# A change to a kernel

A Trainium2 kernel in Tile. Each change is traced through the code before it is run; then its result is given, and at the end why.

## The inputs

From the reference program:

~~~python
D_MODEL = 1024
BATCH = 1
SEQ = 512
DEPTH = 1
HEAD_DIM = 64
N_Q_HEADS = 8
N_KV_HEADS = 2
Q_GROUP = N_Q_HEADS // N_KV_HEADS
ATTN_WIDTH = N_Q_HEADS * HEAD_DIM
KV_WIDTH = N_KV_HEADS * HEAD_DIM
WINDOW = 128
ATTN_BLOCK = 128
ROPE_DIM = HEAD_DIM // 4
ROPE_THETA = 500000.0
N_G_HEADS = 8
G_HEAD_DIM = 64
GMLP_WIDTH = N_G_HEADS * G_HEAD_DIM
CHUNK = 128
MIX_WIDTH = ATTN_WIDTH + GMLP_WIDTH
IN_WIDTH = ATTN_WIDTH + 2 * KV_WIDTH + 2 * GMLP_WIDTH
SPLITS = (ATTN_WIDTH, ATTN_WIDTH + KV_WIDTH, ATTN_WIDTH + 2 * KV_WIDTH,
          ATTN_WIDTH + 2 * KV_WIDTH + GMLP_WIDTH)
N_EXPERTS = 32
TOP_K = 4
D_EXPERT = D_MODEL
SWIGLU_LIMIT = 7.0
SWIGLU_ALPHA = 1.702
EXPERT_BLOCK = 256
LN_EPS = 1e-5
DEEPNORM_ALPHA = (2.0 * DEPTH) ** 0.25
DEEPNORM_BETA = (8.0 * DEPTH) ** -0.25
kernel_name = "hybrid_swa_sink_gmlp_moe_deepnorm"
_first_inputs = setup_inputs
_narrow_inputs = setup_inputs
~~~

The reference program's inputs, by name, type and shape:

~~~text
x: float32 [1, 512, 1024]
positions: int32 [1, 512]
ln_in_g: float32 [1024]
ln_in_b: float32 [1024]
w_in: float32 [1, 1024, 1792]
b_in: float32 [1, 1792]
sinks: float32 [1, 8]
gn_g: float32 [1, 64]
gn_b: float32 [1, 64]
w_s: float32 [1, 8, 128, 128]
b_s: float32 [1, 8, 128]
w_out: float32 [1, 1024, 1024]
b_out: float32 [1, 1024]
ln1_g: float32 [1, 1024]
ln1_b: float32 [1, 1024]
w_router: float32 [1, 1024, 32]
b_router: float32 [1, 32]
w_gate_up: float32 [1, 32, 1024, 2048]
b_gate_up: float32 [1, 32, 2048]
w_down: float32 [1, 32, 1024, 1024]
b_down: float32 [1, 32, 1024]
ln2_g: float32 [1, 1024]
ln2_b: float32 [1, 1024]
~~~

## The kernel

This version passes the check below. Parts that the changes do not touch are left out, as marked.

~~~python
import math
from contextlib import ExitStack, contextmanager
import numpy as np
import concourse.bass as bass
import concourse.tile as tile
from concourse import mybir
from concourse._compat import with_exitstack
from concourse.masks import make_identity
F32 = mybir.dt.float32
F32R = mybir.dt.float32r
BF = mybir.dt.bfloat16
I32 = mybir.dt.int32
# ... lines 13 to 17 left out
PSUM = bass.MemoryType.PSUM
P = 128
D = 1024
S = 512
T = S // P
KT = D // P
HD = 64
NQ = 8
NKV = 2
E = 32
# ... lines 28 to 35 left out
NSPLIT = 6
# ... lines 37 to 57 left out
PLAN = "L SS SS X SS SS X SS SS " + "L " * 13 + "SS SS"
@with_exitstack
def kernel_body(ctx: ExitStack, tc: tile.TileContext, x, pos, gb_in, w_in, b_in, sinks,
                      gn_g, gn_b, w_sT, b_sT, w_out, b_out, ln1_g, ln1_b, w_router, b_router,
                      w_gu, b_gu, w_dn, b_dn, ln2_g, ln2_b, out, plan=PLAN):
    nc = tc.nc
    def rows(ap, n):
        return bass.AP(tensor=ap.tensor, offset=ap.offset, ap=[[0, P], [1, n]])
    const = ctx.enter_context(tc.tile_pool(name="const", bufs=1))
    ring = ctx.enter_context(tc.tile_pool(name="ring", bufs=NRING_A, reuse_waits="tile"))
    split = ctx.enter_context(tc.tile_pool(name="split", bufs=NSPLIT))
    dram = ctx.enter_context(tc.tile_pool(name="dram", bufs=1, space=bass.MemoryType.DRAM))
    h1d = dram.tile([S, D], F32, name="h1d")
    keep = ctx.enter_context(tc.tile_pool(name="keep", bufs=1))
# ... lines 72 to 84 left out
    def ring_tile(shape):
        if len(rings) == 1:
            return ring.tile(shape, F32, name="raw")
        i = turn[0]
        turn[0] = (i + 1) % (NRING_A + NRING_B)
        return rings[0 if i < NRING_A else 1][0].tile(shape, F32, name="raw")
    def load_w(src):
        raw = ring_tile([P, 4, 512])
        nc.sync.dma_start(out=raw, in_=src)
        return raw
# ... lines 95 to 106 left out
    def split_half(src, eng=None):
        hi = split.tile([P, 2, 512], F32R, name="hi")
        lo = split.tile([P, 2, 512], F32R, name="lo")
        nc.scalar.copy(out=hi, in_=src)
# ... lines 111 to 113 left out
        eng.tensor_sub(lo, src, hi)
        return hi, lo
    class Stream:
        def __init__(self):
            self.raw, self.parts, self.taken, self.done = [], {}, 0, 0
        def add(self, raw):
            self.raw.append(raw)
        def ahead(self, eng=None):
            raw = self.raw[self.done // 2]
            self.parts[self.done] = split_half(raw[:, 2 * (self.done % 2):2 * (self.done % 2) + 2], eng)
            self.done += 1
        def take(self, look=LOOK, eng=None):
            q = self.taken
            self.taken += 1
            while self.done <= q + look and self.done < 2 * len(self.raw):
                self.ahead(eng)
            return self.parts.pop(q)
    stream = Stream()
    def neg_rsqrt(pool, dst, src, shape, scale, tag, vec=None):
        w = pool.tile([P, 3] + shape, F32, name=tag, bufs=2)
        a, y, z = w[:, 0], w[:, 1], w[:, 2]
        vec = vec or nc.vector
        vec.tensor_scalar(a, src, scale / 2, EPS / 2, op0=OP.mult, op1=OP.add)
        vec.tensor_scalar(y.bitcast(I32), a.bitcast(I32), -0.5, SEED, op0=OP.mult, op1=OP.add)
        for it in range(3):
            if shape == [1]:
                vec.tensor_scalar(z, y, y, a, op0=OP.mult, op1=OP.mult)
            else:
                vec.tensor_mul(z, y, y)
                vec.tensor_mul(z, z, a)
            if shape == [1]:
                vec.tensor_scalar(dst if it == 2 else y, z, 1.5, y, op0=OP.subtract, op1=OP.mult)
            else:
                vec.scalar_tensor_tensor(dst if it == 2 else y, z, 1.5, y, op0=OP.subtract, op1=OP.mult)
    def finish(pool, mv, n):
        rb = pool.tile([P, 2, n], F32, name="rb%d" % n, bufs=2)
        neg_rsqrt(pool, rb[:, 0], mv[:, :, 1], [n], 1.0, "nr%d" % n)
# ... lines 151 to 156 stand in the diff
    with ExitStack() as pc:
        def rpool(stack, name, bufs):
            return stack.enter_context(tc.tile_pool(name=name, bufs=bufs, side="right", reuse_waits="tile"))
        pw = rpool(pc, "pw", 1)
        wk = rpool(pc, "wk", 2)
        pi = pc.enter_context(ExitStack())
        pin = rpool(pi, "pin", 1)
        p0 = pi.enter_context(ExitStack())
        pst = rpool(p0, "pst", 1)
        xs = x.rearrange("o (t p) d -> p (o t) d", p=P)
        win = w_in.rearrange("o (k p) e -> p (o k) e", p=P)
        gbt = pst.tile([16, P], F32, name="gbt")
        post = pst.tile([P, T], I32, name="post")
        nc.sync.dma_start(out=hn[:, 0], in_=xs[:, 0])
        nc.scalar.dma_start(out=gbt, in_=gb_in)
        nc.scalar.dma_start(out=post, in_=pos)
        raws = [load_w(win[:, 0:4, 0:512])]
        nc.sync.dma_start(out=hn[:, 1], in_=xs[:, 1])
        raws.append(load_w(win[:, 4:8, 0:512]))
        for t in (2, 3):
            nc.sync.dma_start(out=hn[:, t], in_=xs[:, t])
# ... lines 178 to 193 left out
        raw_kv = ring.tile([P, 4, 512], F32, name="raw")
        nc.sync.dma_start(out=raw_kv.rearrange("p a b -> p (a b)").rearrange("p (k n) -> p k n", n=256),
                          in_=win[:, :, 512:768])
        raws.append(raw_kv)
        bin_t = pin.tile([P, 768], F32, name="bin")
        nc.sync.dma_start(out=bin_t, in_=rows(b_in, 768))
        bg_raw = pst.tile([33, D], F32, name="bgr")
        nc.gpsimd.memset(bg_raw, 0.0)
        for p in (0, 32):
            nc.sync.dma_start(out=bg_raw[p:p + 1], in_=bass.AP(tensor=b_in.tensor, offset=b_in.offset + 768,
                                                              ap=[[0, 1], [1, D]]))
# ... lines 205 to 209 left out
        for dst, src in ((sink_t, rows(sinks, NQ)), (bst, b_sT), (gng, rows(gn_g, HD)), (gnb, rows(gn_b, HD)), (wst, w_sT)):
            nc.sync.dma_start(out=dst, in_=src)
        for c in (1280, 768):
            raws += [load_w(win[:, 0:4, c:c + 512]), load_w(win[:, 4:8, c:c + 512])]
        bo = pin.tile([P, D], F32, name="bo")
        nc.sync.dma_start(out=bo, in_=rows(b_out, D))
        wov = w_out.rearrange("o (k p) e -> p (o k) e", p=P)
        gbb = ring_tile([P, 4, 512]).rearrange("p a b -> p (a b)").rearrange("p (a d) -> p a d", d=D)
        for j in range(2):
            nc.sync.dma_start(out=gbb[:, j], in_=bass.AP(tensor=gb_in.tensor, offset=gb_in.offset + j * D,
                                                         ap=[[0, P], [1, D]]))
        for c in (0, 512):
            raws += [load_w(wov[:, 0:4, c:c + 512]), load_w(wov[:, 4:8, c:c + 512])]
        for raw in raws:
            stream.add(raw)
# ... lines 225 to 228 left out
        tT = pw.tile([P, 2, KT, S], F32R, name="tT")
# ... lines 230 to 239 left out
        def bn(t, j):
            if t not in st:
                st[t] = wk.tile([P, 2, 6], F32, name="st%d" % t, bufs=1)
            nc.vector.bn_stats(st[t][:, j], hn[:, t, j * 512:(j + 1) * 512])
        def norm_in(ts):
            mv = wk.tile([P, len(ts), 2], F32, name="mv%d" % len(ts))
            for j, t in enumerate(ts):
                nc.vector.bn_aggr(mv[:, j], st[t])
            r, b = finish(wk, mv, len(ts))
            for j, t in enumerate(ts):
                nc.vector.tensor_scalar(hn[:, t], hn[:, t], r[:, j:j + 1], b[:, j:j + 1], op0=OP.mult, op1=OP.add)
        def turn_in(ts, q, eng):
# ... lines 252 to 256 left out
            for i in range(kn):
                for j, t in enumerate(ts):
                    k = q * kn + i
                    nc.tensor.transpose(pt[:, (i * n + j) * P:(i * n + j + 1) * P], hn[:, t, k * P:(k + 1) * P], ident)
            for i in range(kn):
                k = q * kn + i
                o = pt[:, i * n * P:(i + 1) * n * P]
                if eng == "v":
                    nc.vector.tensor_scalar(hf[:, i], o, gb[:, 0, k:k + 1], gb[:, 1, k:k + 1], op0=OP.mult, op1=OP.add)
# ... lines 266 to 270 left out
        accq = [ps_one() for _ in range(T)]
# ... lines 272 to 285 left out
        def rotary():
# ... lines 287 to 299 left out
            def rnd(dst, src, scale):
                v.tensor_scalar(dst, src, scale, MAGIC, op0=OP.mult, op1=OP.add)
                v.tensor_scalar(dst, dst, -MAGIC, None, op0=OP.add)
# ... lines 303 to 323 left out
            v.tensor_scalar(trm[:, 1], trm[:, 0], math.pi / 2, None, op0=OP.add)
# ... lines 325 to 328 left out
        with in_order():
# ... lines 330 to 334 left out
            wq.append(stream.take(0, nc.vector))
            wq.append(stream.take(0, nc.gpsimd))
# ... lines 337 to 344 left out
            wq.append(stream.take(0, nc.gpsimd))
            wq.append(stream.take(0, nc.gpsimd))
# ... lines 347 to 356 left out
            wkv.append(stream.take(0, nc.gpsimd))
            wkv.append(stream.take(0, nc.gpsimd))
            for _ in rot:
# ... lines 360 to 375 left out
            bg = pin.tile([33, D], F32R, name="bg")
# ... lines 377 to 388 left out
        kT = att.tile([P, NKV, 2, S], F32R, name="kT")
# ... lines 390 to 406 left out
        def gating():
            for c, dst in ((512, gv), (0, gu)):
                acc = [ps_one() for _ in range(T)]
                for q in range(4):
                    hi, lo = stream.take(3, nc.gpsimd)
# ... lines 412 to 420 left out
            acc = [ps_one() for _ in range(T)]
            parts = [stream.take(1 - q, nc.gpsimd) for q in range(2)]
# ... lines 423 to 431 left out
        def spatial(g):
# ... lines 433 to 436 left out
            for j in range(4):
                h = 4 * g + j
                gs = gu[:, :, h * HD:(h + 1) * HD]
                nc.vector.scalar_tensor_tensor(gs, pmv[j], bst[:, h:h + 1], gs, op0=OP.add, op1=OP.mult)
        def turn_out(t, k0):
            src = gu if k0 else qk
            pt = ps_m()
            for k in range(4):
                nc.tensor.transpose(pt[:, k * P:(k + 1) * P], src[:, t, k * P:(k + 1) * P], ident)
# ... lines 446 to 453 left out
        def run(n):
            for _ in range(n):
# ... lines 456 to 484 left out
        A = {}
        empty = [att.tile([P, 4, P], F32, name="sb", bufs=2) for _ in range(2)]
        for sb in empty:
            nc.gpsimd.memset(sb, NEG)
        def scores(n, g):
# ... lines 490 to 500 left out
            A[n, g] = sp, sb
        def largest(n, g):
            sp, sb = A[n, g]
# ... lines 504 to 506 left out
            nc.vector.reduce_max(sm[:, 0], sb, axis=AX.X)
# ... lines 508 to 510 left out
            A[n, g] = sb, sm
        def exps(n, g):
            sb, sm = A[n, g]
# ... lines 514 to 517 left out
        def turn_p(n, g):
            sb, sm = A[n, g]
# ... lines 520 to 531 left out
            A[n, g] = pcur, pprv, sm
        def values(n, g):
            pcur, pprv, sm = A[n, g]
# ... lines 535 to 541 left out
            A[n, g] = po, sm
        def weighted(n, g):
            po, sm = A.pop((n, g))
# ... lines 545 to 547 left out
        def gate_norm():
            gm = pin.tile([P, 2, T, NQ], F32, name="gm")
            sq = [gu[:, t:t + 2].rearrange("p t (h d) -> p t h d", d=HD) for t in (0, 2)]
            sh = [P, 2, NQ, HD]
            for t in (0, 2):
                nc.vector.reduce_sum(gm[:, 0, t:t + 2], gvh[:, t:t + 2], axis=AX.X)
                nc.vector.tensor_scalar(gm[:, 0, t:t + 2], gm[:, 0, t:t + 2], 1.0 / HD, None, op0=OP.mult)
                nc.gpsimd.tensor_tensor(gvh[:, t:t + 2], gvh[:, t:t + 2],
                                        gm[:, 0, t:t + 2, :, None].to_broadcast(sh), op=OP.subtract)
# ... lines 557 to 560 left out
            for t in (0, 2):
                nc.vector.reduce_sum(gm[:, 1, t:t + 2], sq[t // 2], axis=AX.X)
            yield
            neg_rsqrt(pin, gm[:, 0], gm[:, 1], [T, NQ], 1.0 / HD, "nr8")
            for t in (0, 2):
                gt = gvh[:, t:t + 2]
                eng = nc.gpsimd if t == 0 else nc.vector
                eng.tensor_tensor(gt, gt, gm[:, 0, t:t + 2, :, None].to_broadcast(sh), op=OP.mult)
# ... lines 569 to 571 left out
        def residual_in():
# ... lines 573 to 575 left out
            for t in range(T):
                nc.gpsimd.tensor_mul(hn[:, t], hn[:, t], gbb[:, 0])
                nc.gpsimd.tensor_add(hn[:, t], hn[:, t], gbb[:, 1])
# ... lines 579 to 581 left out
        def slot(i):
            a, b = ((divmod(j, 2)) if 0 <= j < 2 * T else None for j in (i, i - 1))
# ... lines 584 to 607 left out
        with in_order():
# ... lines 609 to 611 left out
            for q in range(4):
                for t in (2, 3):
                    query(t, q)
                if q:
                    stream.ahead(nc.gpsimd)
# ... lines 617 to 637 left out
            for i in range(2 * T + 1):
# ... lines 639 to 641 left out
                elif i in (3, 5):
                    next(gn)
                elif i > 5:
# ... lines 645 to 655 left out
            for _ in res:
# ... lines 657 to 661 left out
        rings.append((ring_b, NRING_B))
        wk2 = rpool(pc, "wk2", 2)
        l1 = [wk2.tile([P, D], F32, name="bc") for _ in range(2)]
        nc.sync.dma_start(out=l1[0], in_=rows(ln1_g, D))
        nc.sync.dma_start(out=l1[1], in_=rows(ln1_b, D))
        nc.scalar.activation(l1[0], l1[0], AF.Copy, scale=-1.0)
        wr = wk2.tile([P, KT, E], F32, name="wr", bufs=1)
        nc.sync.dma_start(out=wr, in_=w_router.rearrange("o (k p) e -> p (o k) e", p=P))
        lb = wk2.tile([KT, P], F32, name="lb", bufs=1)
        nc.sync.dma_start(out=lb, in_=ln1_b.rearrange("o (k p) -> (o k) p", p=P))
        brt = wk2.tile([P, E], F32, name="brt", bufs=1)
        nc.sync.dma_start(out=brt, in_=rows(b_router, E))
        wrh = wk2.tile([P, KT, 2, E], F32R, name="wrh", bufs=1)
# ... lines 675 to 687 left out
        itok = rt.tile([P, S], F32, name="itok")
        iota(itok, S)
        oneb = rt.tile([P, P], BF, name="oneb")
        nc.gpsimd.memset(oneb, 1.0)
        before = rt.tile([P, P], BF, name="before")
# ... lines 693 to 698 left out
        nc.vector.tensor_scalar(base, ie, -1.0, float(E - 1), op0=OP.mult, op1=OP.add)
# ... lines 700 to 704 left out
            nc.vector.tensor_add(tmpc[:, 0:1], tmpc[:, 0:1], tmpc[:, 3:4])
        nc.vector.tensor_scalar(tmpc[:, 1:2], tmpc[:, 0:1], 0.0, 1.0e6 - (E - 1), op0=OP.is_equal, op1=OP.mult)
        nc.vector.tensor_scalar(tmpc[:, 2:3], tmpc[:, 0:1], -1.0, float(E - 1), op0=OP.mult, op1=OP.add)
        nc.vector.tensor_add(tmpc[:, 2:3], tmpc[:, 2:3], tmpc[:, 1:2])
        zro = rt.tile([P, E], F32, name="zro")
        nc.gpsimd.memset(zro, 0.0)
        aux = rt.tile([P, T, E, 4], F32R, name="aux")
        aux0 = rt.tile([P, T, 4], F32R, name="aux0")
        tok = rt.tile([P, T, 2], F32R, name="tok")
        for t in range(T):
            nc.vector.tensor_copy(aux[:, t, :, 3], zro)
            nc.vector.tensor_scalar(aux[:, t, :, 0], zro, prow, float(t * P), op0=OP.add, op1=OP.add)
            nc.vector.tensor_copy(aux0[:, t, 3:4], zro[:, 0:1])
            nc.vector.tensor_scalar(tok[:, t], zro[:, 0:2], prow, float(t * P), op0=OP.add, op1=OP.add)
            nc.vector.tensor_scalar(aux0[:, t, 0:1], zro[:, 0:1], prow, float(t * P), op0=OP.add, op1=OP.add)
        two = wk2.tile([2 * E, E], F32, name="two", bufs=1)
# ... lines 721 to 727 stand in the diff
        G = keep.tile([P, T, E], F32, name="G")
        M2 = rt.tile([P, T, 4, E], BF, name="M2")
        M2f = rt.tile([P, T, E], F32, name="M2f")
        def hidden():
            return wk2.tile([P, KT, 2, P], F32R, name="hT", bufs=1)
        def router_bias():
            pt = ps_m()
            nc.tensor.transpose(pt[:, 0:KT], lb, ident[0:KT, 0:KT])
            lbT = wk2.tile([P, KT], F32, name="lbT", bufs=1)
            nc.vector.tensor_copy(lbT, pt[:, 0:KT])
            yield
            pt = ps_m()
            for k in range(KT):
                nc.tensor.matmul(pt[0:1, 0:E], lhsT=lbT[:, k:k + 1], rhs=wr[:, k], start=k == 0, stop=k == KT - 1)
            row = wk2.tile([1, E], F32, name="row", bufs=1)
            nc.vector.tensor_copy(row, pt[0:1, 0:E])
# ... lines 744 to 748 left out
        Q, L = {}, {}
        def second(t, ks):
            if t not in L:
                L[t] = ps_one() if t else ps_pair("accD")[:, 0]
            for k in ks:
                hi, lo = sp2[2 + k // 2]
                three(L[t], t, k, hi[:, k % 2], lo[:, k % 2], k == 0, k == KT - 1)
        def add(t, c):
            if t not in Q:
                Q[t] = wk2.tile([P, 4], F32, name="q1")
            h = hn[:, t, c * 512:(c + 1) * 512]
            a = L[t] if c else first[0][t]
            nc.vector.scalar_tensor_tensor(h, a, 1.0, h, op0=OP.mult, op1=OP.add, accum_out=Q[t][:, c:c + 1])
        def center(t):
            q = Q[t]
# ... lines 764 to 770 stand in the diff
            neg_rsqrt(wk, q[:, 3:4], q[:, 3:4], [1], 1.0 / D, "nr1", nc.gpsimd if t < T - 1 else nc.vector)
        def turn_h(t):
            hT = L[t, "h"] = hidden()
            for c in range(2):
                pt = ps_m()
                for j in range(4):
                    k = c * 4 + j
                    nc.tensor.transpose(pt[:, j * P:(j + 1) * P], L[t, "g"][:, k * P:(k + 1) * P], ident)
                pv = pt.rearrange("p (k q) -> p k q", k=4)
                ks = slice(c * 4, c * 4 + 4)
                nc.scalar.copy(out=hT[:, ks, 0], in_=pv)
                nc.vector.tensor_sub(hT[:, ks, 1], pv, hT[:, ks, 0])
        def logits(t):
            hT, pl = L[t, "h"], L[t]
            for k in range(KT):
                nc.tensor.matmul(pl[0:2 * E, 0:2 * P], lhsT=wrh[:, k].rearrange("p a e -> p (a e)"), rhs=hT[:, k],
                                 start=k == 0, stop=k == KT - 1)
            lt = wk.tile([2 * E, 2 * P], F32, name="lt")
            nc.scalar.copy(out=lt, in_=pl[0:2 * E, 0:2 * P])
            L[t, "t"] = lt
        def gather_logits(t):
            lt = L[t, "t"]
            pl = L[t, "l"] = ps_m()
            for j in range(2):
                nc.tensor.matmul(pl[:, 0:E], lhsT=lt[:, j * P:(j + 1) * P], rhs=two, start=j == 0, stop=j == 1)
        def scaled(t):
            r, g = Q[t][:, 3:4], L[t, "g"]
            if t < T - 1:
                nc.scalar.activation(hn[:, t], g, AF.Copy, scale=r)
                nc.gpsimd.tensor_add(hn[:, t], hn[:, t], l1[1])
            else:
# ... lines 802 to 808 stand in the diff
            m8 = wk.tile([P, 8], F32, name="m8")
            i8 = wk.tile([P, 8], U32, name="i8")
            tk = rt.tile([P, 4, 4], F32, name="tk%d" % (t % 2))
            nc.vector.max(out=m8, in_=lg)
            nc.vector.tensor_scalar(tk[:, 2, 0:1], m8[:, 0:1], -1.0, None, op0=OP.mult)
            nc.scalar.activation(tk[:, 1], m8[:, 0:4], AF.Exp, bias=tk[:, 2, 0:1], scale=1.0,
                                 accum_out=tk[:, 2, 1:2])
            nc.vector.max_index(i8, m8, lg)
            nc.vector.tensor_copy(tk[:, 0], i8[:, 0:4])
            eq = rt.tile([P, 4, E], F32, name="eq%d" % (t % 2))
            sh = [P, 4, E]
            nc.vector.tensor_tensor(eq, ie[:, None, :].to_broadcast(sh), tk[:, 0, :, None].to_broadcast(sh), op=OP.is_equal)
            nc.vector.reduce_sum(M2f[:, t], eq.rearrange("p j e -> p e j"), axis=AX.X)
            nc.vector.tensor_copy(M2[:, t, 0], M2f[:, t])
            L[t, "k"] = tk, eq
        def gates(t):
            tk, eq = L[t, "k"]
            sh = [P, 4, E]
            nc.vector.tensor_tensor(eq, eq, tk[:, 1, :, None].to_broadcast(sh), op=OP.mult)
            nc.vector.reduce_sum(G[:, t], eq.rearrange("p j e -> p e j"), axis=AX.X)
            nc.vector.reciprocal(tk[:, 2, 2:3], tk[:, 2, 1:2])
            nc.vector.tensor_scalar(G[:, t], G[:, t], tk[:, 2, 2:3], None, op0=OP.mult)
        pp = []
        def places(t):
            if not pp:
                pp.append(ps_pair("accD")[:, 0])
            o = pp[0][:, t * E:(t + 1) * E]
            for u in range(t):
                nc.tensor.matmul(o, lhsT=oneb, rhs=M2[:, u, 0], start=u == 0, stop=False)
# ... lines 838 to 850 stand in the diff
                            place_own(u)
                if t:
                    turn_h(t - 1)
                if t < T:
                    second(t, range(0, 3))
# ... lines 856 to 862 stand in the diff
                    second(t, range(3, 5))
                if t == 0:
# ... lines 865 to 872 stand in the diff
                if t == 0:
                    next(rb)
# ... lines 875 to 906 stand in the diff
    tabf = tab.bitcast(F32)
    oh0 = rt.tile([P, T, P], F32R, name="oh0")
    with in_order():
        place_own(T - 1)
        pv = pp[0][:, 0:T * E].rearrange("p (t e) -> p t e", e=E)
        v0 = rt.tile([P, T], F32, name="v0")
        nc.vector.scalar_tensor_tensor(v0, pv[:, :, 0], 1.0, M2f[:, :, 0], op0=OP.add, op1=OP.mult)
        for t in range(T):
            nc.vector.tensor_scalar(oh0[:, t], slot1[:, 0:P], v0[:, t:t + 1], None, op0=OP.is_equal)
        pi0 = ps_m()
        for t in range(T):
            nc.tensor.matmul(pi0[:, 0:2], lhsT=oh0[:, t], rhs=tok[:, t], start=t == 0, stop=t == T - 1)
        idx0 = rt.tile([P, 1], I32, name="idx0")
        nc.vector.tensor_copy(idx0, pi0[:, 0:1])
        xg0 = rt.tile([P, D], F32, name="xg0")
        nc.gpsimd.indirect_dma_start(out=xg0, out_offset=None, in_=h1d,
                                     in_offset=bass.IndirectOffsetOnAxis(ap=idx0[:, :1], axis=0))
        XG[u0] = xg0
        gates(T - 1)
        nc.vector.scalar_tensor_tensor(tab[:, 0], pv, 1.0, M2f, op0=OP.add, op1=OP.mult)
    nc.vector.tensor_copy(tab[:, 1], G)
    nc.vector.tensor_sub(tab[:, 2], G, tab[:, 1])
    nc.vector.tensor_copy(aux0[:, :, 1:3], tabf[:, 1:3, :, 0].rearrange("p a t -> p t a"))
    psp.close()
    ps[0] = ctx.enter_context(tc.tile_pool(name="ps", bufs=1, space=PSUM, reuse_waits="tile"))
# ... lines 932 to 938 stand in the diff
        nc.vector.tensor_copy(M2[:, :, 1:4], M2[:, :, 0:1].to_broadcast([P, T, 3, E]))
        pc_ = ps_m()
        for t in range(T):
            nc.tensor.matmul(pc_[:, 0:1], lhsT=M2[:, t].rearrange("p a e -> p (a e)"), rhs=oneb[:, 0:1],
                             start=t == 0, stop=t == T - 1)
        pr_ = ps_m()
        for t in range(T):
            nc.tensor.matmul(pr_[:, 0:E], lhsT=oneb, rhs=M2[:, t, 0], start=t == 0, stop=t == T - 1)
        cc = moe.tile([P, 2], F32, name="cc")
        nc.vector.tensor_copy(cc[:, 0:1], pc_[:, 0:1])
        nc.vector.scalar_tensor_tensor(cc[:, 1:2], cc[:, 0:1], float(E), tmpc[:, 2:3], op0=OP.mult, op1=OP.add)
        rowk = moe.tile([P, E], F32, name="rowk")
        nc.vector.scalar_tensor_tensor(rowk, pr_[:, 0:E], float(E), base, op0=OP.mult, op1=OP.add)
        nc.vector.tensor_scalar(rowk, rowk, cc[:, 1:2], None, op0=OP.is_gt)
        nc.vector.reduce_sum(cc[:, 0:1], rowk, axis=AX.X)
# ... lines 954 to 957 left out
        nc.vector.tensor_copy(order, po_[0:1, 0:E])
    def tables():
        trt = mw.tile([E, 3, S], F32R, name="y")
# ... lines 961 to 978 left out
        nc.gpsimd.memset(capr[:, 0:1 + nx + nl - 1], 128.0)
        if nx:
            nc.gpsimd.memset(capr[:, 1:1 + nx], 192.0)
# ... lines 982 to 984 left out
        nc.vector.reduce_sum(ovs, gover.rearrange("p t e -> p e t"), axis=AX.X)
# ... lines 986 to 989 left out
        nc.vector.reduce_sum(ovt, pg[0:1, 0:E], axis=AX.X)
# ... lines 991 to 996 left out
    def residual():
        wdn = mw.tile([3 * E, S], F32R, name="sh", bufs=1)
        braw = mw.tile([3 * E, D], F32, name="sg")
        for j in range(3):
            nc.gpsimd.dma_start(out=braw[j * E:(j + 1) * E], in_=b_dn[0])
        bdn = mw.tile([3 * E, D], F32R, name="y")
        nc.scalar.copy(out=bdn, in_=braw)
        nc.vector.tensor_sub(bdn[E:E2], braw[E:E2], bdn[E:E2])
        gl = mw.tile([P, T, 3, E], F32, name="oh", bufs=1)
        for j, a in enumerate((1, 1, 2)):
            nc.gpsimd.tensor_copy(gl[:, :, j], tabf[:, a])
        pg = ps_m()
        for t in range(T):
            nc.tensor.transpose(pg[0:3 * E, t * P:(t + 1) * P], gl[:, t].rearrange("p a e -> p (a e)"), ident)
        nc.vector.tensor_copy(wdn, pg[0:3 * E])
        for t in range(T):
            for c in range(2):
                pg = ps_m()
                nc.tensor.matmul(pg, lhsT=wdn[:, t * P:(t + 1) * P], rhs=bdn[:, c * 512:(c + 1) * 512],
                                 start=True, stop=True)
# ... lines 1017 to 1050 stand in the diff
        wq = 64 if pair and not off else P
        for q in range(P // wq):
            for t in range(T):
                nc.vector.tensor_scalar(oh[:, t, q * wq:(q + 1) * wq], slot1[:, off:off + wq],
                                        vpos[:, t, r + q:r + q + 1], None, op0=OP.is_equal)
        yield
        pa = ps_m()
        na = 4 * (P // wq)
        for t in range(T):
            nc.tensor.matmul(pa[:, 0:na], lhsT=oh[:, t],
                             rhs=aux[:, t, r:r + na // 4].rearrange("p r a -> p (r a)"),
                             start=t == 0, stop=t == T - 1)
        sl = mw.tile([P, 4], F32, name="sl", bufs=5)
        idx = mw.tile([P, 1], I32, name="idx", bufs=2)
        for q in range(P // wq):
            h = slice(q * wq, q * wq + wq)
# ... lines 1067 to 1070 left out
        xg = mw.tile([P, D], F32, name="xg", bufs=1)
        nc.gpsimd.indirect_dma_start(out=xg, out_offset=None, in_=h1d,
                                     in_offset=bass.IndirectOffsetOnAxis(ap=idx[:, :1], axis=0))
        XG[u] = xg
        yield
    def prep_t(u):
        pair = u[2]
        xg = XG.pop(u)
# ... lines 1079 to 1101 left out
    def scatter(u):
        sh = mw.tile([P, S], F32R, name="sh", bufs=1)
# ... lines 1104 to 1106 left out
        for t in range(T):
            for c in range(2):
# ... lines 1109 to 1111 left out
                h = hn[:, t, c * 512:(c + 1) * 512]
# ... lines 1113 to 1126 left out
    def drain(g):
        for _ in g:
            pass
    def drain_all():
        while side:
            drain(side.pop(0)[0])
# ... lines 1133 to 1135 left out
    def units(i):
        r, w, m = steps[i]
        if w == "X":
            return [(r, 0, False), (r, P, True)]
        if w == "L":
            return [(r, 0, False)]
        return [(r - m, 0, True)]
    def mms(outs, src, pair, hs, ls, first, last):
        for o, h, l in zip(outs, hs, ls):
            st = src[0]
            nc.tensor.matmul(o, lhsT=st, rhs=h, start=first, stop=False)
            nc.tensor.matmul(o, lhsT=st, rhs=l, start=False, stop=last and pair)
        if not pair:
            for o, h in zip(outs, hs):
                nc.tensor.matmul(o, lhsT=src[1], rhs=h, start=False, stop=last)
    routing()
    pa0 = ps_m()
    for t in range(T):
        nc.tensor.matmul(pa0[:, 0:4], lhsT=oh0[:, t], rhs=aux0[:, t], start=t == 0, stop=t == T - 1)
    SL[u0] = mw.tile([P, 4], F32, name="sl", bufs=5)
    nc.vector.tensor_copy(SL[u0][:, 0:3], pa0[:, 0:3])
# ... lines 1157 to 1181 stand in the diff
        us = units(i)
        sels = {}
        for pair in sorted({u[2] for u in us}):
            sels[pair] = mw.tile([P, P], F32R, name="sel%d" % pair, bufs=1)
            nc.vector.tensor_scalar(sels[pair], mhalf[:, int(pair)], perm[:, r:r + 1], None, op0=OP.mult)
        state[i] = dict(us=us, sels=sels, pend=[], hT={}, dn=None)
    groups = []
    for i in range(NS):
        groups += [u for u in units(i) if u not in groups]
    def load_group(u):
        n = groups.index(u)
        if u not in XG:
            yield from prep(u)
            yield 6
        yield from prep_t(u)
        if n + 1 < len(groups):
            yield from prep(groups[n + 1])
    def plan_prep(i, ph):
        if i + 1 >= NS:
            return
        w, (_, w1, m1) = steps[i][1], steps[i + 1]
        if w1 == "S" and m1 == 1:
            return
        nu = units(i + 1)
        if ph == "A" and w != "X":
            side.insert(1 if i == 0 else 0, [load_group(nu[0]), 0])
        if ph == "D0":
            if w == "X":
                side.insert(0, [load_group(nu[0]), 0])
            if w1 == "X":
                side.insert(0, [load_group(nu[1]), 0])
    def swiglu(i, accs, c):
        r, w, m = steps[i]
        st = state[i]
        for u, acc in zip(st["us"], accs):
# ... lines 1217 to 1228 left out
            nc.vector.scalar_tensor_tensor(g[0:n_, 1], g[0:n_, 1], 1.0, g[0:n_, 0], op0=OP.add, op1=OP.mult)
            def tr(u=u, g=g, pair=pair, n_=n_):
# ... lines 1231 to 1234 left out
                d = [mw.tile([P, 4, P], F32R, name="hT%d" % c, bufs=3) for _ in range(1 if pair else 2)]
# ... lines 1236 to 1239 left out
            st["pend"].append(tr)
    def phase_up(i, c):
        st = state[i]
        m = steps[i][2]
        accs = [ps_acc() for _ in st["us"]]
# ... lines 1245 to 1249 left out
        for k in range(KT):
            if k % 2 == 0:
                fetch_next()
            hi, lo = stream.take()
# ... lines 1254 to 1256 left out
            if k >= 3 and waiting["pend"]:
                waiting["pend"].pop(0)()
# ... lines 1259 to 1262 left out
        while waiting["pend"]:
            waiting["pend"].pop(0)()
        swiglu(i, accs, c)
    def phase_down(i, half):
        st = state[i]
        m = steps[i][2]
        while half and st["pend"]:
            st["pend"].pop(0)()
        if half == 0:
            st["dn"] = [ps_acc() for _ in st["us"]]
            if i == NS - 1:
                st["dn"].append(ps_acc())
        for k in range(half * 4, half * 4 + 4):
            if k % 2 == 0:
                fetch_next()
            hi, lo = stream.take()
            for u, a in zip(st["us"], st["dn"]):
                b = st["dn"][1] if i == NS - 1 else a
# ... lines 1281 to 1284 left out
    def settle(left=0):
        while len(scat) > left:
            ent = scat.pop(0)
# ... lines 1288 to 1290 left out
    def output(i, u, a, y, c, end=False):
        m = steps[i][2]
# ... lines 1293 to 1305 left out
    def y_tile(i, u):
        if steps[i][1:] != ("S", 1):
# ... lines 1308 to 1310 left out
    def outputs(i):
        for u, a in zip(state[i]["us"], state[i]["dn"]):
# ... lines 1313 to 1315 left out
            if steps[i][1:] != ("S", 0):
                scat.append([scatter(u), 0])
                side.append(scat[-1])
        state.pop(i - 1, None)
    ov = out.rearrange("o (t p) d -> p (o t) d", p=P)
    def norm_params():
        gb2 = ring.tile([P, 4, 512], F32, name="raw").rearrange("p a b -> p (a b)").rearrange("p (a d) -> p a d", d=D)
        nc.sync.dma_start(out=gb2[:, 0], in_=rows(ln2_g, D))
        nc.sync.dma_start(out=gb2[:, 1], in_=rows(ln2_b, D))
        nc.gpsimd.tensor_scalar(gb2[:, 0], gb2[:, 0], -1.0, None, op0=OP.mult)
        return gb2
    def norm_out(sums, gb2):
        q = rt.tile([P, 2, T], F32, name="q2")
        zs = [ring.tile([P, 4, 512], F32, name="raw") for _ in range(2)]
        z = [zs[t // 2].rearrange("p a b -> p (a b)")[:, t % 2 * D:t % 2 * D + D] for t in range(T)]
        for t in range(T):
            m = q[:, 0, t:t + 1]
            nc.vector.tensor_scalar(m, sums[:, t, 0:1], sums[:, t, 1:2], -1.0 / D, op0=OP.add, op1=OP.mult)
            junk = ps_acc().rearrange("p a b -> p (a b)")
            nc.scalar.activation(junk, hn[:, t], AF.Square, bias=m, scale=1.0, accum_out=q[:, 1, t:t + 1])
        for ts in ((0, 1), (2, 3)):
            for t in ts:
                if t:
                    nc.vector.scalar_tensor_tensor(z[t], hn[:, t], q[:, 0, t:t + 1], gb2[:, 0], op0=OP.add, op1=OP.mult)
            r = q[:, 1, ts[0]:ts[0] + 2]
            neg_rsqrt(rt, r, r, [2], 1.0 / D, "nrz")
            if not ts[0]:
                nc.vector.tensor_mul(q[:, 0, 0:1], q[:, 0, 0:1], q[:, 1, 0:1])
                nc.scalar.activation(z[0], hn[:, 0], AF.Identity, scale=q[:, 1, 0:1], bias=q[:, 0, 0:1])
                nc.gpsimd.tensor_mul(z[0], z[0], gb2[:, 0])
                nc.gpsimd.tensor_add(z[0][:, 0:512], z[0][:, 0:512], gb2[:, 1, 0:512])
        for t in (1, 2, 3):
            nc.vector.scalar_tensor_tensor(z[t], z[t], q[:, 1, t:t + 1], gb2[:, 1], op0=OP.mult, op1=OP.add)
            nc.sync.dma_start(out=ov[:, t], in_=z[t])
        nc.vector.tensor_add(z[0][:, 512:D], z[0][:, 512:D], gb2[:, 1, 512:D])
        nc.scalar.dma_start(out=ov[:, 0], in_=z[0])
    def ending():
        i = NS - 1
        st = state[i]
        u, m = st["us"][0], steps[i][2]
        while st["pend"]:
            st["pend"].pop(0)()
        drain_all()
        gb2 = norm_params()
        sh = mw.tile([P, S], F32R, name="sh", bufs=1)
# ... lines 1361 to 1364 left out
        def place(t, c):
# ... lines 1366 to 1368 left out
            h = hn[:, t, c * 512:(c + 1) * 512]
            nc.vector.scalar_tensor_tensor(h, pt, 1.0, h, op0=OP.mult, op1=OP.add, accum_out=sums[:, t, c:c + 1])
        for c in range(2):
            for k in range(4, KT):
                if k % 2 == 0:
                    hi, lo = stream.take()
# ... lines 1375 to 1382 left out
    for i, ph in seq:
        if ph == "A":
            begin(i)
        if ph in ("A", "D0"):
            plan_prep(i, ph)
        if i == NS - 1 and ph == "D1":
            ending()
            break
        if i == NS - 1 and ph == "D0":
            lo_turn[1] = lo_turn[0]
        if ph in ("A", "B"):
            phase_up(i, int(ph == "B"))
        else:
            phase_down(i, int(ph == "D1"))
        if ph == "D0":
# ... lines 1398 to 1401 left out
        if ph == "D1":
# ... lines 1403 to 1405 left out
    some = nc.values_load(over[0:1, E:E + 1], min_val=0, max_val=S * TOPK)
    with tc.If(some > 0), ExitStack() as po:
        ob = po.enter_context(tc.tile_pool(name="ob", bufs=1))
        ow = po.enter_context(tc.tile_pool(name="ow", bufs=2))
        xa = ob.tile([P, 2, KT, S], F32R, name="xa")
        ha = ob.tile([P, 2, KT, S], F32R, name="ha")
        for t in range(T):
            xt = ow.tile([P, D], F32, name="xt")
            nc.sync.dma_start(out=xt, in_=h1d[t * P:(t + 1) * P, :])
# ... lines 1415 to 1419 left out
        gun = w_gu.rearrange("o e (k p) (g c j) -> o e k p g c j", p=P, g=2, c=4)
        dnn = w_dn.rearrange("o e (k p) (c j) -> o e k p c j", p=P, c=2)
        with tc.For_i(0, E, 1) as rv:
            more = nc.values_load(over[0:1, bass.ds(rv, 1)], min_val=0, max_val=S)
            with tc.If(more > 0):
                ev = nc.sync.value_load(order[0:1, bass.ds(rv, 1)], min_val=0, max_val=E - 1)
                gcol = ow.tile([P, T], F32, name="gcol")
                nc.sync.dma_start(out=gcol, in_=god[:, :, bass.ds(rv, 1)].rearrange("p t o -> p (t o)"))
                def dense(src, c, k, raw_src, accs):
                    raw = ow.tile([P, 512], F32, name="raw2")
                    nc.sync.dma_start(out=raw.rearrange("p (g j) -> p g j", j=raw_src.shape[-1]), in_=raw_src)
                    hi = ow.tile([P, 512], F32R, name="hi2")
                    lo = ow.tile([P, 512], F32R, name="lo2")
                    nc.scalar.copy(out=hi, in_=raw)
                    nc.vector.tensor_sub(lo, raw, hi)
                    for t in range(T):
                        o = accs[t // 2][:, t % 2]
                        a, b = (src[:, j, k, t * P:(t + 1) * P] for j in range(2))
# ... lines 1438 to 1440 left out
                for c in range(4):
                    br = ow.tile([P, 2, 256], F32, name="br")
                    nc.sync.dma_start(out=br, in_=b_gu[0, bass.ds(ev, 1)].rearrange("o (g c j) -> o g c j", g=2, c=4)[
                        :, :, c].to_broadcast([P, 2, 256]))
                    accs = [ps_acc(), ps_acc()]
                    for k in range(KT):
                        dense(xa, c, k, gun[0, bass.ds(ev, 1), k, :, :, c].rearrange("o p g j -> p (o g) j"), accs)
                    for t in range(T):
# ... lines 1449 to 1453 left out
                        nc.vector.scalar_tensor_tensor(g[:, 1], g[:, 1], 1.0, g[:, 0], op0=OP.add, op1=OP.mult)
# ... lines 1455 to 1461 left out
                for c in range(2):
                    accs = [ps_acc(), ps_acc()]
                    for k in range(KT):
                        dense(ha, c, k, dnn[0, bass.ds(ev, 1), k, :, c].rearrange("o p j -> p o j"), accs)
                    for t in range(T):
                        h = hn[:, t, c * 512:(c + 1) * 512]
                        nc.vector.scalar_tensor_tensor(h, accs[t // 2][:, t % 2], gcol[:, t:t + 1], h,
                                                       op0=OP.mult, op1=OP.add)
        sums = ob.tile([P, T, 2], F32, name="sums")
        nc.vector.reduce_sum(sums, hn.rearrange("p t (c d) -> p t c d", c=2), axis=AX.X)
        norm_out(sums, norm_params())
_OUT = (1, 512, 1024)
def _layout(i):
    i = {k: np.asarray(v) for k, v in i.items()}
    a = {
# ... lines 1477 to 1481 left out
        "w_router": i["w_router"], "b_router": i["b_router"], "w_gu": i["w_gate_up"], "b_gu": i["b_gate_up"],
        "w_dn": i["w_down"], "b_dn": i["b_down"], "ln2_g": i["ln2_g"], "ln2_b": i["ln2_b"],
    }
    return {k: np.ascontiguousarray(v) for k, v in a.items()}
def kernel(**inputs):
# ... lines 1487 to 1490 left out
    for name, a in _layout(inputs).items():
        arrays[f"in_{name}_dram"] = a
        args.append(nc.dram_tensor(f"in_{name}_dram", a.shape, mybir.dt.from_np(a.dtype), kind="ExternalInput").ap())
    args.append(nc.dram_tensor("out_0_dram", _OUT, F32, kind="ExternalOutput").ap())
# ... lines 1495 to 1498 left out
~~~

## The check

Each version is built for the chip and then run in the instruction-level simulator with its race detector on. The run must end, and the outputs must be finite and agree with the reference within bounds. A version can fail by a data race, a semaphore race, a deadlock, NaN or inf, wrong values, a read of memory that it has not written, or a refusal by the build. The simulator fills memory that was never written with NaN and refuses most reads of bytes that still belong to an earlier tile. Tile gives a tile its slot at its first write; tiles of one tag take their slots in the order in which the code first writes them, while other ready work may be reordered; a deadlock over slots is found when the kernel is built.

## Change 1, to the kernel above

~~~diff
--- before.py
+++ after.py
@@ -151,6 +151,69 @@
         nc.vector.tensor_mul(rb[:, 1], mv[:, :, 0], rb[:, 0])
         nc.vector.tensor_scalar(rb[:, 0], rb[:, 0], -1.0, None, op0=OP.mult)
         return rb[:, 0], rb[:, 1]
+    words = plan.split()
+    nx, nl, ns = words.count("X"), words.count("L"), 2 * words.count("SS")
+    assert words[0] == "L" and nx + nl + ns == E
+    nxt = {"X": 1, "L": 1 + nx, "SS": nx + nl}
+    steps = []
+    for i, w in enumerate(words):
+        if i == 0:
+            steps.append((0, "L", 0))
+        elif w == "SS":
+            steps += [(nxt[w], "S", 0), (nxt[w] + 1, "S", 1)]
+            nxt[w] += 2
+        else:
+            steps.append((nxt[w], w, 0))
+            nxt[w] += 1
+    cap = [0] * E
+    for r, w, _ in steps:
+        cap[r] = {"X": 192, "L": 128, "S": 64}[w]
+    order = keep.tile([1, E], I32, name="order")
+    guv = w_gu.rearrange("o e (k p q) (g c j) -> o e k p q c g j", p=P, q=2, g=2, c=2)
+    dnv = w_dn.rearrange("o e (k p q) d -> o e k p (q d)", p=P, q=2)
+    regs = {}
+    def expert(i):
+        r = steps[i][0]
+        if i == 0:
+            return 0
+        if r not in regs:
+            regs[r] = nc.sync.value_load(order[0:1, r:r + 1], min_val=0, max_val=E - 1)
+        return regs[r]
+    def fetch(i, j):
+        e = expert(i)
+        raw = ring_tile([P, 4, 512])
+        sel = e if i == 0 else bass.ds(e, 1)
+        if j < 8:
+            c, k = divmod(j, 4)
+            src = guv[0, e, k, :, :, c] if i == 0 else guv[0, sel, k, :, :, c].rearrange("o p q g j -> p (o q) g j")
+            nc.sync.dma_start(out=raw.rearrange("p (q g) j -> p q g j", g=2), in_=src)
+        else:
+            src = dnv[0, e, j - 8] if i == 0 else dnv[0, sel, j - 8].rearrange("o p n -> p (o n)")
+            nc.sync.dma_start(out=raw.rearrange("p a b -> p (a b)"), in_=src)
+        stream.add(raw)
+    def fetch_cols(i, c):
+        raw = ring_tile([P, 4, 512])
+        for j in range(2):
+            src = dnv[0, bass.ds(expert(i), 1), 2 + j].rearrange("o p (q d) -> p (o q) d", q=2)
+            nc.sync.dma_start(out=raw[:, 2 * j:2 * j + 2], in_=src[:, :, c * 512:(c + 1) * 512])
+        stream.add(raw)
+    NS = len(steps)
+    seq = []
+    for i in range(NS):
+        seq.append((i, "A"))
+        if i:
+            seq.append((i - 1, "D1"))
+        seq += [(i, "B"), (i, "D0")]
+    seq.append((NS - 1, "D1"))
+    span = {"A": range(0, 4), "B": range(4, 8), "D0": range(8, 10), "D1": range(10, 12)}
+    todo = [(i, j) for i, ph in seq for j in span[ph]]
+    def fetch_next():
+        if todo:
+            i, j = todo.pop(0)
+            if i < NS - 1 or j < 10:
+                fetch(i, j)
+            else:
+                fetch_cols(i, j - 10)
     ident = const.tile([P, P], F32)
     make_identity(nc, ident)
     hn = keep.tile([P, T, D], F32, name="hn")
@@ -721,7 +784,7 @@
         for j in range(2):
             nc.gpsimd.tensor_copy(two[j * E:(j + 1) * E], ident[j * E:(j + 1) * E, j * E:(j + 1) * E])
         bt = rt.tile([P, D], F32R, name="bt")
-        braw = wk2.tile([P, D], F32, name="braw", bufs=1)
+        braw = wk2.tile([P, D], F32, name="gm", bufs=2)
         for j in range(4):
             nc.sync.dma_start(out=braw[j * E:(j + 1) * E], in_=b_gu[0, :, j // 2 * D:j // 2 * D + D])
         sp2 = [stream.take(5 - q) for q in range(6)]
@@ -764,7 +827,7 @@
             nc.vector.tensor_scalar(q[:, 2:3], q[:, 0:1], q[:, 1:2], -1.0 / D, op0=OP.add, op1=OP.mult)
             junk = wk2.tile([P, D], BF, name="junk", bufs=1)
             nc.scalar.activation(junk, hn[:, t], AF.Square, bias=q[:, 2:3], scale=1.0, accum_out=q[:, 3:4])
-            gm = L[t, "g"] = wk2.tile([P, D], F32, name="gm", bufs=1)
+            gm = L[t, "g"] = wk2.tile([P, D], F32, name="gm", bufs=2)
             for c in range(2):
                 cs = slice(c * 512, c * 512 + 512)
                 nc.vector.scalar_tensor_tensor(gm[:, cs], hn[:, t, cs], q[:, 2:3], l1[0][:, cs], op0=OP.add, op1=OP.mult)
@@ -802,7 +865,8 @@
                 for c in range(2):
                     cs = slice(c * 512, (c + 1) * 512)
                     nc.vector.scalar_tensor_tensor(hn[:, t, cs], g[:, cs], r, l1[1][:, cs], op0=OP.mult, op1=OP.add)
-            (nc.gpsimd if t < T - 1 else nc.scalar).dma_start(out=h1d[t * P:(t + 1) * P, :], in_=hn[:, t])
+        def store(t):
+            nc.scalar.dma_start(out=h1d[t * P:(t + 1) * P, :], in_=hn[:, t])
         def route(t):
             lg = wk.tile([P, E], F32, name="lg")
             nc.vector.scalar_tensor_tensor(lg, L[t, "l"][:, 0:E], Q[t][:, 3:4], brt, op0=OP.mult, op1=OP.add)
@@ -838,13 +902,15 @@
         def place_own(t):
             nc.tensor.matmul(pp[0][:, t * E:(t + 1) * E], lhsT=before, rhs=M2[:, t, 0], start=t == 0, stop=True)
         rb = router_bias()
+        for _ in range(12):
+            fetch_next()
         with in_order():
             for t in range(T + 1):
                 if t < T:
                     for k in range(4, KT):
                         out_half(t, k, sp2)
                     add(t, 0)
-                if t == T:
+                else:
                     for u in range(T):
                         places(u)
                         if u < T - 1:
@@ -856,7 +922,9 @@
                 if t:
                     logits(t - 1)
                 if t == T:
+                    gates(T - 2)
                     scaled(t - 1)
+                    store(t - 1)
                 if t == 0:
                     next(rb)
                 if t < T:
@@ -865,8 +933,10 @@
                     next(rb)
                 if t:
                     gather_logits(t - 1)
+                    if t < T:
+                        scaled(t - 1)
                     route(t - 1)
-                if 1 < t <= T:
+                if 1 < t < T:
                     gates(t - 2)
                 if t < T:
                     second(t, range(5, 7))
@@ -875,32 +945,21 @@
                 if t < T:
                     second(t, range(7, 8))
                     add(t, 1)
+                    if t:
+                        store(t - 1)
                     center(t)
-                if 0 < t < T:
-                    scaled(t - 1)
-                if t == 1:
+                if t == T - 1:
+                    for _ in range(2):
+                        stream.ahead(nc.gpsimd)
+                if t == T:
+                    for _ in range(4):
+                        stream.ahead(nc.gpsimd)
+                if t == 0:
                     nc.scalar.copy(out=bt, in_=braw)
                     for j in (1, 3):
                         nc.gpsimd.tensor_sub(bt[j * E:(j + 1) * E], braw[j * E:(j + 1) * E], bt[j * E:(j + 1) * E])
     moe = late.enter_context(tc.tile_pool(name="moe", bufs=1, reuse_waits="tile"))
     mw = late.enter_context(tc.tile_pool(name="mw", bufs=2, reuse_waits="tile"))
-    words = plan.split()
-    nx, nl, ns = words.count("X"), words.count("L"), 2 * words.count("SS")
-    assert words[0] == "L" and nx + nl + ns == E
-    nxt = {"X": 1, "L": 1 + nx, "SS": nx + nl}
-    steps = []
-    for i, w in enumerate(words):
-        if i == 0:
-            steps.append((0, "L", 0))
-        elif w == "SS":
-            steps += [(nxt[w], "S", 0), (nxt[w] + 1, "S", 1)]
-            nxt[w] += 2
-        else:
-            steps.append((nxt[w], w, 0))
-            nxt[w] += 1
-    cap = [0] * E
-    for r, w, _ in steps:
-        cap[r] = {"X": 192, "L": 128, "S": 64}[w]
     XT, XG, SL, YH = {}, {}, {}, {}
     u0 = (0, 0, False)
     tab = moe.tile([P, 3, T, E], F32R, name="tab")
@@ -932,7 +991,6 @@
     vpos = moe.tile([P, T, E], F32, name="vpos")
     perm = moe.tile([P, E], F32, name="perm")
     permr = moe.tile([E, E], F32R, name="permr")
-    order = keep.tile([1, E], I32, name="order")
     over = keep.tile([1, E + 1], I32, name="over")
     god = dram.tile([P, T, E], F32, name="god")
     def routing():
@@ -1017,34 +1075,6 @@
                 h = hn[:, t, c * 512:(c + 1) * 512]
                 nc.vector.scalar_tensor_tensor(h, h, ALPHA, pg, op0=OP.mult, op1=OP.add)
                 yield
-    guv = w_gu.rearrange("o e (k p q) (g c j) -> o e k p q c g j", p=P, q=2, g=2, c=2)
-    dnv = w_dn.rearrange("o e (k p q) d -> o e k p (q d)", p=P, q=2)
-    regs = {}
-    def expert(i):
-        r = steps[i][0]
-        if i == 0:
-            return 0
-        if r not in regs:
-            regs[r] = nc.sync.value_load(order[0:1, r:r + 1], min_val=0, max_val=E - 1)
-        return regs[r]
-    def fetch(i, j):
-        e = expert(i)
-        raw = ring_tile([P, 4, 512])
-        sel = e if i == 0 else bass.ds(e, 1)
-        if j < 8:
-            c, k = divmod(j, 4)
-            src = guv[0, e, k, :, :, c] if i == 0 else guv[0, sel, k, :, :, c].rearrange("o p q g j -> p (o q) g j")
-            nc.sync.dma_start(out=raw.rearrange("p (q g) j -> p q g j", g=2), in_=src)
-        else:
-            src = dnv[0, e, j - 8] if i == 0 else dnv[0, sel, j - 8].rearrange("o p n -> p (o n)")
-            nc.sync.dma_start(out=raw.rearrange("p a b -> p (a b)"), in_=src)
-        stream.add(raw)
-    def fetch_cols(i, c):
-        raw = ring_tile([P, 4, 512])
-        for j in range(2):
-            src = dnv[0, bass.ds(expert(i), 1), 2 + j].rearrange("o p (q d) -> p (o q) d", q=2)
-            nc.sync.dma_start(out=raw[:, 2 * j:2 * j + 2], in_=src[:, :, c * 512:(c + 1) * 512])
-        stream.add(raw)
     def prep(u):
         r, off, pair = u
         oh = mw.tile([P, T, P], F32R, name="oh", bufs=1)
@@ -1157,25 +1187,6 @@
     nc.vector.tensor_add(SL[u0][:, 1:2], SL[u0][:, 1:2], SL[u0][:, 2:3])
     drain(prep_t(u0))
     side += [[tables(), 0], [residual(), 0]]
-    NS = len(steps)
-    seq = []
-    for i in range(NS):
-        seq.append((i, "A"))
-        if i:
-            seq.append((i - 1, "D1"))
-        seq += [(i, "B"), (i, "D0")]
-    seq.append((NS - 1, "D1"))
-    span = {"A": range(0, 4), "B": range(4, 8), "D0": range(8, 10), "D1": range(10, 12)}
-    todo = [(i, j) for i, ph in seq for j in span[ph]]
-    def fetch_next():
-        if todo:
-            i, j = todo.pop(0)
-            if i < NS - 1 or j < 10:
-                fetch(i, j)
-            else:
-                fetch_cols(i, j - 10)
-    for _ in range(12):
-        fetch_next()
     state = {}
     def begin(i):
         r, w, m = steps[i]
~~~

### Trace

1. Hunks in order.
 - Hunk 1: `words`, `steps`, `cap`, `order`, `guv`, `dnv`, `regs`, `expert`, `fetch`, `fetch_cols`, `seq`, `todo`, `fetch_next` move up, before `ident`.
 - Hunk 2: `braw` goes from its own tag (bufs=1) to tag `gm`, bufs=2.
 - Hunk 3: `gm` in `center` goes from bufs=1 to 2.
 - Hunk 4: the `h1d` store leaves `scaled` and becomes `store(t)`, on the scalar queue for every t.
 - Hunk 5: twelve `fetch_next()` calls are placed before the router's `in_order` block; `if t == T` becomes `else`.
 - Hunks 6 to 8: `gates`, `scaled` and `store` are re-placed, six `stream.ahead(nc.gpsimd)` are added, and the `bt` copy moves to t == 0.
 - Remaining hunks: the old copies are removed, with the old `for _ in range(12): fetch_next()` that stood after `routing()`.

2. Hunks 2 and 3, tag `gm`, two slots of [128, 1024] F32. First writes in code order: braw (its four DMAs), gm of t=0, gm of t=1, gm of t=2, gm of t=3. Does gm(1) need braw's slot before braw's readers are written? Readers of braw are `nc.scalar.copy(out=bt, in_=braw)` and the two `tensor_sub` for j = 1, 3, now under `if t == 0` after `center(0)`. gm(1) is first written in `center(1)`, at t=1. gm(2) takes gm(0)'s slot; its readers `turn_h(0)` and `scaled(0)` stand at t=1, ahead of `center(2)` at t=2. gm(3) takes gm(1)'s slot; `turn_h(1)` and `scaled(1)` stand at t=2. No cycle arises, and shapes are equal.

3. Hunk 4 and the re-placed stores. `scaled(t-1)` runs at t = 1, 2, 3 after `gather_logits(t - 1)`, and at t = 4 beside `logits(3)`. `store(t-1)` follows at t = 1, 2, 3 after `add(t, 1)`, and at t = 4 right after `scaled(3)`. Thus rows 0..511 of `h1d` are all stored once, each after the write of `hn[:, t]`. A scalar-queue DMA out of SBUF is legal with equal dtypes. The gather `in_=h1d` for `xg0` comes later in code, so Tile puts its wait on the four stores.

4. `gates`. Before: `if 1 < t <= T: gates(t - 2)` covered 0, 1, 2. After: t = 2, 3 give gates(0), gates(1), and `gates(T - 2)` at t = 4 gives gates(2). `gates(T - 1)` is unchanged. gates(2) now stands before `route(3)`, and reads `L[2, "k"]`, set by `route(2)` at t = 3. tk0 and eq0, needed by gates(2), are not reused until a `route(4)` that does not exist. Covered.

5. The six `ahead` calls. Does `split` with NSPLIT = 6 have free slots? `sp2` holds six halves. `sp2[0..1]` are read by `out_half`, and `sp2[2 + k // 2]` with k = 0..7 gives 2..5 in `second`. At t = T-1 the last reads, `second(3, range(7, 8))`, are written before the `if t == T - 1` block. Two `ahead`s there and four at t = T make six, matching six slots whose readers all precede them. They index `self.raw[self.done // 2]`, which needs three new raws; the twelve fetches have added them by then. This closes on the code order.

6. Hunk 1 and 5 together: who writes what the moved fetches read? `fetch_next` pops `todo`. `seq` begins (0,"A"), (0,"B"), (0,"D0"), (1,"A"), (0,"D1"), because `(i - 1, "D1")` is appended only after `(i, "A")`. With `span`: (0,A) gives j = 0..3, (0,B) gives 4..7, (0,D0) gives 8, 9. That is ten entries. Entries eleven and twelve are (1, 0) and (1, 1).

7. First ten trips: `expert(0)` returns 0 by `if i == 0: return 0`, so the source is static, `guv[0, 0, k, :, :, c]` or `dnv[0, 0, j - 8]`. Nothing is read from SBUF. These are safe at the new place.

8. Trip eleven, `fetch(1, 0)`: `e = expert(1)`. PLAN is "L SS SS X ...", so `steps[1]` is `(nx + nl, "S", 0)`; the words hold 2 X and 14 L, so r = 16. 16 is not in `regs`, so `nc.sync.value_load(order[0:1, 16:17], min_val=0, max_val=E - 1)` is emitted here. Trip twelve reuses `regs[16]`.

9. Who has written `order` by then? Its printed writer is `nc.vector.tensor_copy(order, po_[0:1, 0:E])` inside `routing`. `routing()` is called after the router loop, after `place_own(T - 1)` and the new PSUM pool. In the old text the twelve fetches stood after that call; now they stand before the loop that computes even M2, from which the counts and the ranking come. Hunk 1 creates `order = keep.tile([1, E], I32, name="order")` with no memset after it.

10. Could Tile make the load wait for the later copy? Dependencies follow the order in which instructions are traced: a read waits on earlier writes. The later `tensor_copy` would instead wait for the load (write after read). A wait on the future write would also be wrong by program meaning. So the load meets a tile with no earlier write, and a tile gets its slot only at its first write. The bytes are either unfilled or whatever lies there. Some lines between are left out, but the values of `order` depend on M2, which does not exist until `route`, so no correct value can stand there.

11. Could this end as wrong values? `min_val=0, max_val=E - 1` limits the index, and NaN-filled bytes read as int32 are no valid expert; a wrong expert would follow only if the read itself were accepted. The read is met first. The other names that the moved code uses, `ring_tile`, `stream`, `w_gu` and `w_dn`, exist before their use, and `rings.append` precedes the calls.

12. Weighing: the tag sharing, stores, gates and split slots hold on the printed lines. The one certain fault, on every schedule, is that the eleventh moved `fetch_next()` loads expert 1's index from `order` before `routing()` writes it. The forecast is a read of memory never written; a build-time refusal or stall over that unslotted tile is a lesser possibility.

Verdict before the run: it reads memory that it has not written, or goes out of bounds (chance of passing: 4 in 100).

### Result

The version read memory that it had not written, or went out of bounds.

~~~text
RuntimeError: Attempt to read data for sbuf tensor order_73 (id: 6) accessed memory that's uninitialized
~~~

## Trying a fix

Steps 8 to 10 found it: `order_73` in the message is `order`, read by the eleventh moved `fetch_next()`, todo entry (1, 0), before `routing()` fills it. The repair tried here keeps ten static fetches early and issues the last two after `routing()`, at their former place.

~~~diff
--- before.py
+++ after.py
@@ -903,5 +903,5 @@
             nc.tensor.matmul(pp[0][:, t * E:(t + 1) * E], lhsT=before, rhs=M2[:, t, 0], start=t == 0, stop=True)
         rb = router_bias()
-        for _ in range(12):
+        for _ in range(10):
             fetch_next()
         with in_order():
@@ -1188,4 +1188,6 @@
     drain(prep_t(u0))
     side += [[tables(), 0], [residual(), 0]]
+    for _ in range(2):
+        fetch_next()
     state = {}
     def begin(i):
~~~

The ten early fetches all belong to expert 0 and never touch `order`; the first `value_load` now follows its copy. The fetch order and the total of twelve before the first phase stay the same. Six `ahead` calls use three raws, fewer than ten. The remaining risk is a fault that the first one hid, in the left-out ring sizes, the shared `gm` slots or the early splits; it looks small. Chance of passing: 86 in 100.

The patched version passed the check.

The run confirms that nothing on the checked path reads `order` before it is written, and that the outputs agree; the patched version was not run on a chip. The patch cures the fault. Ten of the twelve fetches stay ahead of the router loop, and the early place of the two fetches for step 1 is given up. The printed code shows no second place to mend. The `gm` slots, stores and splits passed together, so no hunk is proven alone.

## Why change 1 failed

The deciding rule, that unwritten memory may as a rule not be read, comes from the check; the order of load and write comes from the code. Before the change all twelve calls stood after `routing()`, which protected the load.

A chip would be harmed (not run): the index would be stale bytes, giving the wrong expert's weights for step 1 or an address out of range, and the Trainium skill's hang guide names a read or write at an invalid address, followed by an abort, as the likely cause of a DMA that never completes.

The trace in hindsight. Steps 6, 8 and 9 decided it. Recounted: 2 X, 14 L and 8 SS words give 2 + 14 + 16 = 32 experts; the first ten pops are step 0; r = 16; six `ahead` halves need three raws. The result settles step 12's lesser possibility: the build did not refuse or stall over the unwritten tile, and the simulator stopped at the read. It also settles step 11: the read is refused before any wrong value. Steps 2 to 5 are consistent with the patched version, which leaves those lines alone and passed. Step 10 noted left-out lines but did not lean on them; step 5's `out_half` reads lie in left-out lines.

To carry over. When a prefetch loop with a fixed trip count is moved earlier, expand its work list entry by entry and find the first one whose address is loaded from a computed table; it must stay after that table's write.
